# A change to a kernel

A Trainium2 kernel in raw Bass. Each change is traced through the code before it is run; then its result is given, and at the end why.

## The inputs

From the reference program:

~~~python
D_MODEL = 1024
BATCH = 1
SEQ = 256
DEPTH = 2
MEM_LEN = 256
Q_BLOCK = 128
RMS_EPS = 1e-6
SSM_WIDTH = D_MODEL // 2
SSM_GROUP = 16
SSM_GROUPS = SSM_WIDTH // SSM_GROUP
SSM_STATE = 64
SB_HEADS = 8
SB_HEAD_DIM = 64
SB_WIDTH = SB_HEADS * SB_HEAD_DIM
DA_HEADS = 4
DA_QK_DIM = 64
DA_V_DIM = 2 * DA_QK_DIM
DA_QK_WIDTH = DA_HEADS * 2 * DA_QK_DIM
DA_WIDTH = DA_HEADS * DA_V_DIM
ROT_DIM = DA_QK_DIM // 4
ROPE_THETA = 500000.0
N_BRANCH = 3
BRANCH_WIDTH = 512
XA_HEADS = 4
XA_HEAD_DIM = 128
XA_WIDTH = XA_HEADS * XA_HEAD_DIM
MLP_HIDDEN = 4 * D_MODEL
IN_SPLITS = (SSM_WIDTH, SB_WIDTH, SB_WIDTH, SB_WIDTH, DA_QK_WIDTH, DA_QK_WIDTH, DA_WIDTH, N_BRANCH * D_MODEL)
N_IN = sum(IN_SPLITS)
kernel_name = 'hybrid_s5_stickbreak_diffattn_gated'
~~~

The reference program's inputs, by name, type and shape:

~~~text
x: float32 [1, 256, 1024]
mem: float32 [1, 256, 1024]
positions: int32 [1, 256]
norm_mix: float32 [2, 1024]
w_in: float32 [2, 1024, 6656]
ssm_lam_re: float32 [2, 32, 64]
ssm_lam_im: float32 [2, 32, 64]
ssm_log_dt: float32 [2, 32]
ssm_b_re: float32 [2, 32, 64, 16]
ssm_b_im: float32 [2, 32, 64, 16]
ssm_c_re: float32 [2, 32, 16, 64]
ssm_c_im: float32 [2, 32, 16, 64]
ssm_d: float32 [2, 512]
ssm_w_glu: float32 [2, 512, 1024]
diff_lambda: float32 [2, 4, 64]
diff_subln: float32 [2, 128]
w_branch: float32 [2, 3, 512, 1024]
w_out: float32 [2, 1024, 1024]
norm_cross: float32 [2, 1024]
norm_mem: float32 [2, 1024]
w_xq: float32 [2, 1024, 512]
w_xkv: float32 [2, 1024, 1024]
w_xo: float32 [2, 512, 1024]
norm_mlp: float32 [2, 1024]
w_up: float32 [2, 1024, 4096]
w_down: float32 [2, 4096, 1024]
norm_final: float32 [1024]
~~~

## The kernel

This version passes the check below. Parts that the changes do not touch are left out, as marked.

~~~python
import math
from contextlib import ExitStack
import numpy as np
import concourse.bass as bass
from concourse import mybir
ALU = mybir.AluOpType
ACT = mybir.ActivationFunctionType
AX = mybir.AxisListType
F32 = mybir.dt.float32
F32R = mybir.dt.float32r
I32 = mybir.dt.int32
P = 128
DEPTH, D, T = 2, 1024, 256
NT = T // P
KD = D // P
BW = 512
KB = BW // P
HIDDEN = 4 * D
SB_HEADS, HD = 8, 64
DA_HEADS = 4
XA_HEADS = 4
ROT, ROT_HALF = 16, 8
ROPE_THETA = 500000.0
RMS_EPS = 1e-6
GROUPS, GC, STATES = 32, 16, 64
STILES = GROUPS * STATES // P
SSM_STEPS = STILES // 2
BIG, NEG = 3.0e38, -1.0e30
TWO_PI = 2 * math.pi
PI_HI = float(np.float32(6.28125))
PI_MID = float(np.float32(TWO_PI - 6.28125))
PI_LO = float(np.float32(TWO_PI - 6.28125 - float(np.float32(TWO_PI - 6.28125))))
PI_SAFE = float(np.nextafter(np.float32(math.pi), np.float32(0)))
ROUND = 1.5 * 2.0 ** 23
UW = 2048
RAW, HL = 2, 3
def pool_cols(u):
    return 1024 if u == 0 else 128 if 3 <= u < 10 else 640
R_MIX, R_CROSS, R_MEM, R_MLP, R_D, R_SUBLN, R_LRE, R_LIM, R_DT, R_END = 0, 8, 16, 24, 32, 36, 37, 53, 96, 112
def plan():
    units, name = [], {}
    def add(key, *u):
        name[key] = len(units)
        units.append(u)
    def wide(key, mat, kind, c0, n=2):
        for i in range(n):
            if kind == "T":
                add((key, i), mat, "T", KD, 256, 0, c0 + 256 * i)
            else:
                add((key, i), mat, "N", 4, 512, 4 * (i % 2), c0 + 512 * (i // 2))
# ... lines 51 to 70 left out
    def up(g):
        for i in range(2):
            add(("up", g, i), "w_up", "T", KD, 256, 0, 512 * g + 256 * i)
    def down(g):
        for cb in range(2):
            add(("down", g, cb), "w_down", "N", 4, 512, 4 * g, 512 * cb)
# ... lines 77 to 83 left out
UNITS, AT_UNIT = plan()
NU = len(UNITS)
# ... lines 86 to 88 left out
    def after(u, *stage):
        side[u].append(stage)
# ... lines 91 to 146 left out
SIDE = side_stages()
ACT_PREP_EARLY = set(range(0, 16)) | set(range(AT_UNIT["up", 0, 0], NU))
DVE_PREP_EARLY = set(range(0, 5)) | set(range(AT_UNIT["up", 0, 0], NU))
PREP_BEFORE_EVAC = set(range(AT_UNIT["up", 0, 0], NU))
_RANK = {"sb_p": 0, "da_p": 0, "sb_u": 1, "da_t": -1, "sb_s": 2, "da_s": 2, "da_o": -1, "da_n": 3, "ssm_in": 4, "ssm_rot": 5,
# ... lines 152 to 170 left out
def opens(key):
    if key[0] in ("sv", "dq", "dk", "dv", "xv"):
        return key[1] == 0
    if key[0] == "wout":
        return key[1] % 2 == 0
    if key[0] == "down":
        return key[1] == 0
    return True
def closes(key):
    if key[0] in ("sv", "dq", "dk", "dv", "xv"):
        return key[1] == 1
    if key[0] == "wout":
        return key[1] % 2 == 1
    if key[0] == "down":
        return key[1] == HIDDEN // 512 - 1
    return True
TURN_BANKS = ["X0", "X1", "A2", "A3"]
# ... lines 188 to 200 left out
KEYS = [None] * NU
for _k, _i in AT_UNIT.items():
    KEYS[_i] = _k
BANKS = ["A0", "A1", "A2", "A3", "T0", "T1", "X0", "X1"]
USES = {b: [] for b in BANKS}
# ... lines 206 to 212 left out
OWN_SIGNAL = ("ssm_out", "sb_p", "da_p")
FULLS = {b: [k for k in USES[b] if not (k in AT_UNIT or k == ("down",) or k[0] in OWN_SIGNAL)] for b in BANKS}
class Signal:
    def __init__(self, ctx, nc, name, per_layer, credit=0, step=1):
        self.sem = ctx.enter_context(nc.semaphore(name))
        self.name, self.per_layer, self.credit, self.step, self.made = name, per_layer, credit, step, 0
    def value(self, layer, n):
        return layer * (self.per_layer * self.step) + (n * self.step + self.credit)
class Steps:
    def __init__(self, order, layer=None):
        self.order, self.n, self.last, self.layer = order, 0, None, layer
    def mid(self):
        self.n += 1
        self.last = (self.order, self.n)
        return self.order, 1
    def sig(self, signal, n=None):
        signal.made += 1
        self.last = (signal.sem, signal.value(self.layer, signal.made if n is None else n))
        return signal.sem, 1
    def mark(self, milestones):
        milestones.n += 1
        self.last = (milestones.order, milestones.n)
        return milestones.order, 1
    def at(self, signal, n):
        return signal.sem, signal.value(self.layer, n)
    def mine(self):
        return self.last
def hybrid_trunk(nc, a, out):
    with ExitStack() as ctx:
        def sb(name, shape, dt=F32):
            return ctx.enter_context(nc.sbuf_tensor("s_" + name, shape, dt))
        def sem(name):
            return ctx.enter_context(nc.semaphore(name))
        def signal(name, per_layer, credit=0, step=1):
            s = Signal(ctx, nc, name, per_layer, credit, step)
            signals.append(s)
            return s
# ... lines 250 to 279 left out
        ident = sb("ident", [P, P])
# ... lines 281 to 286 left out
        small = sb("small", [P, 24, STILES])
        stat = sb("stat", [P, 64])
        rope = sb("rope", [P, 2, NT, ROT_HALF])
        lam_all = sb("lam_all", [P, 2, DEPTH])
# ... lines 291 to 305 left out
        def merged(cb):
            return (bT_hi[:, 0:4, :], bT_lo[:, 0:4, :]) if cb == 0 else (hT_hi[:, 4:8, :], hT_lo[:, 4:8, :])
        def macc(cb, j):
            return rot[:, cb, j, :]
# ... lines 310 to 312 left out
        bank = {b: ctx.enter_context(nc.psum_tensor("p_" + b, [P, 512], F32)) for b in BANKS}
# ... lines 314 to 325 left out
        norm_ss = signal("norm_ss", 3 * NT * 2)
# ... lines 327 to 343 left out
        NJ = NT * DA_HEADS
# ... lines 345 to 354 left out
        NUP = 2 * (HIDDEN // 512)
        sq_made, hid_hi, hid_ready = signal("sq_made", NUP), signal("hid_hi", NUP), signal("hid_ready", NUP)
        act_order, dve_order, pool_order = sem("act_order"), sem("dve_order"), sem("pool_order")
        x_landed, mem_landed, pos_landed, lam_landed = sem("x_landed"), sem("mem_landed"), sem("pos_landed"), sem("lam_landed")
        sp_held = sem("sp_held")
        nf_landed, stored = sem("nf_landed"), sem("stored")
        consts_made = sem("consts_made")
        pre_pe, pre_act, pre_dve = sem("pre_pe"), sem("pre_act"), sem("pre_dve")
        end_act, end_dve = sem("end_act"), sem("end_dve")
        def full_at(b, stage):
            return full[b], FULLS[b].index(stage) + 1
        def before(b, use):
            return free[b], USES[b].index(use)
        def freed(b, use):
            return free[b], USES[b].index(use) + 1
        def weight_src(u, l):
            mat, kind, kt, cols, k0, c0 = UNITS[u]
            m = a["w_branch"][l, mat[1]] if isinstance(mat, tuple) else a[mat][l]
            return m.rearrange("(k p) n -> p k n", p=P)[:, k0:k0 + kt, c0:c0 + cols]
        def wslot(tile, u):
            return tile[:, :].rearrange("p (k n) -> p k n", k=UNITS[u][2])
        def f32(ap):
            return ap.bitcast(F32)
        gain_row = {"mix": R_MIX, "cross": R_CROSS, "mlp": R_MLP}
        NORMS = ["mix", "cross", "mlp"]
        SS, R0, VV, TT, RSTD = (stat[:, 2 * i:2 * i + 2] for i in range(5))
        SS1, SS0V = stat[:, 36:38], stat[:, 38:40]
        r_row = tmp[:, 1, 0:T]
        dg = [tmp[:, 0, t * P:t * P + P] for t in range(NT)]
        DNB = [stat[:, 10 + 2 * i:12 + 2 * i] for i in range(2)]
        DMX = stat[:, 14:16]
        DRS = [stat[:, 16 + 2 * i:18 + 2 * i] for i in range(2)]
        DRR, DR2 = stat[:, 20:22], stat[:, 22:23]
        XRS = [stat[:, 24 + 2 * i:26 + 2 * i] for i in range(XA_HEADS)]
        XNB = [stat[:, 32 + 2 * i:34 + 2 * i] for i in range(XA_HEADS)]
        OSS, OR0, OVV, OTT, ORSTD = (stat[:, 40 + 4 * i:44 + 4 * i] for i in range(5))
        GSUB = stat[:, 60:61]
        XSCALE, DSCALE = float(P) ** -0.5, float(HD) ** -0.5
        DT, LD, TH, DECAY, KK, THR, THA, SIN, COS, LBR, LBI, DEN, T1, T2, FR, FI = (small[:, i, :] for i in range(16))
        ROPE_ANGLE = small[:, 23, :]
        def norm_input(which, half, t):
            if which == "mix":
                return free[f"A{2 * half + t}"], 0
            if which == "cross":
                return freed(f"A{2 * half + t}", ("wout", 2 * half))
            return freed(f"A{2 * (1 - half) + t}", ("xo", half))
        def x_part(t, key):
            cb = {"wout": lambda: key[1] // 2, "xo": lambda: key[1], "down": lambda: key[2]}[key[0]]()
            return x[:, t, 512 * cb:512 * cb + 512]
        block = ctx.enter_context(nc.Block())
        @block.sync
        def _(sp):
# ... lines 407 to 409 left out
            with sp.Fori(0, DEPTH) as l:
                st = Steps(None, l)
                def load(dst, src, landed):
                    landed.made += 1
                    sp.dma_start(dst, src).then_inc(landed.sem, 16)
                def load_unit(u):
                    sp.wait_ge(*st.at(hi_made, u - RAW + 1))
                    sp.sem_inc(sp_held, 1)
                    sp.wait_ge(*st.at(lo_made, u - RAW + 1))
                    sp.sem_inc(sp_held, 1)
                    sp.wait_ge(*st.at(lo_made_pool, u - RAW + 1))
                    sp.sem_inc(sp_held, 1)
                    load(wslot(raw[u % RAW], u), weight_src(u, l), raw_landed[u % RAW])
# ... lines 423 to 431 left out
                for u in range(1, NU):
                    load_unit(u)
                    if u == 4:
# ... lines 435 to 439 left out
                        for r, nm in enumerate(("ssm_c_re", "ssm_c_im")):
                            for half in range(2):
                                load(cN[:, r, :].rearrange("p (k h s) -> p k h s", h=2, s=STATES)[:, :, half, :],
                                     a[nm][l].rearrange("(k g) c s -> (g c) k s", g=8), mat_landed)
            sp.wait_ge(unit_done.sem, unit_done.value(DEPTH - 1, AT_UNIT["up", 2, 0]))
            sp.dma_start(uT[:, :, :].rearrange("p k n -> p (k n)"), a["norm_final"].partition_broadcast(P))\
              .then_inc(nf_landed, 16)
# ... lines 447 to 451 left out
        def _(pool):
# ... lines 453 to 456 left out
            nc.gpsimd.memset(prm[:, :], 0.0).then_inc(*cst.mid())
            nc.gpsimd.memset(ident[:, :], 0.0).then_inc(*cst.mid())
            nc.gpsimd.memset(tri[:, :], 1.0).then_inc(*cst.mid())
            nc.gpsimd.memset(ones[:, :], 1.0).then_inc(*cst.mid())
# ... lines 461 to 476 left out
            with pool.Fori(0, DEPTH) as l:
                st = Steps(pool_order, l)
                pool.sem_clear(pool_order)
                def tt(o, i0, i1, op=ALU.mult):
                    return nc.gpsimd.tensor_tensor(o, i0, i1, op)
                def prep(u):
                    pool.wait_ge(*st.at(hi_made, u + 1))
                    c = UW - pool_cols(u)
                    tt(w_lo[u % HL][:, c:], raw[u % RAW][:, c:], f32(w_hi[u % HL][:, c:]), ALU.subtract).then_inc(*st.sig(lo_made_pool))
                cur = [small[:, 16:18, :], small[:, 18:20, :]]
                def power(k):
# ... lines 488 to 500 left out
                    def part(i):
                        return ptmp[:, 128 * i:128 * i + STILES * n].rearrange("p (s n) -> p s n", n=n)
# ... lines 503 to 511 left out
                    pool.wait_ge(*st.mine())
                    tt(table[:, 0, :, n:2 * n], part(0), part(1), ALU.subtract).then_inc(*st.mid())
                    tt(table[:, 1, :, n:2 * n], part(2), part(3), ALU.add).then_inc(*st.mid())
                    if k < 7:
                        nxt = cur[(k + 1) % 2]
                        tt(nxt[:, 0, :], sq[0], sq[1], ALU.subtract).then_inc(*st.mid())
                        tt(nxt[:, 1, :], sq[2], sq[2], ALU.add).then_inc(*st.mid())
                    pool.wait_ge(*st.mine())
                def rotations(i):
# ... lines 521 to 527 left out
                    pool.wait_ge(*st.mine())
                    tt(o[0], o[0], pt, ALU.subtract).then_inc(*st.mid())
                    tt(o[1], ar, bi).then_inc(*st.mid())
                    pool.wait_ge(*st.mine())
# ... lines 532 to 534 left out
                def states_im(i):
                    cs, sn = rot[:, i % 2, 0, :], rot[:, i % 2, 1, :]
                    pool.wait_ge(*st.at(s_used, i))
                    pool.wait_ge(*st.at(v_ready, i + 1))
                    tt(s_re_im[:, 1, :], v_re_im[:, 0, :], sn).then_inc(*st.mid())
                    tt(ptmp[:, :], v_re_im[:, 1, :], cs).then_inc(*st.mid())
                    pool.wait_ge(*st.mine())
                    tt(s_re_im[:, 1, :], s_re_im[:, 1, :], ptmp[:, :], ALU.add).then_inc(*st.sig(s_im_ready))
                def rotate(w):
# ... lines 544 to 555 left out
                    pool.wait_ge(*st.mine())
                    tt(t1, t1, h[0], ALU.subtract).then_inc(*st.mid())
                    tt(t2, t2, h[1], ALU.add).then_inc(*st.sig(rope_done))
                for u in range(-1, NU):
# ... lines 560 to 573 left out
                            states_im(s[1])
                        elif s[0] == "rope":
                            rotate(s[1])
                pool.wait_ge(*st.mine())
        @block.scalar
        def _(act):
            def fn(o, i, f=ACT.Copy, **kw):
                return nc.scalar.activation(o, i, f, **kw)
            ast = Steps(pre_act)
            act.dma_start(att[:, 0:512], a["diff_lambda"].rearrange("l k n -> (l k n)").partition_broadcast(P))\
               .then_inc(lam_landed, 16)
            act.dma_start(stat[:, 62:64].bitcast(I32), a["positions"][0].rearrange("(t p) -> p t", p=P),
                          allow_slow_non_contiguous=True).then_inc(pos_landed, 16)
            act.preload_act_table_set("natural_log_exp_and_others")
            act.wait_ge(pre_dve, 1)
            act.wait_ge(mem_landed, 16)
            for t in range(NT):
                fn(memT[:, 4 * t:4 * t + 4, :].rearrange("p k n -> p (k n)"), xn[:, t, :], ACT.Square,
                        accum_out=SS[:, t:t + 1]).then_inc(*ast.mid())
                act.wait_ge(*ast.mine())
            fn(R0, SS, ACT.Ln, scale=1.0 / D, bias=eps[:, 0:1]).then_inc(*ast.mid())
            act.wait_ge(*ast.mine())
            fn(R0, R0, ACT.Exp, scale=-0.5).then_inc(*ast.mid())
            act.wait_ge(*ast.mine())
            act.wait_ge(pre_dve, 4)
            fn(stat[:, 28:32], stat[:, 24:28], ACT.Exp).then_inc(*ast.mid())
            act.wait_ge(*ast.mine())
            act.wait_ge(x_landed, 16)
            with act.Fori(0, DEPTH) as l:
                st = Steps(act_order, l)
                act.sem_clear(act_order)
                act.preload_act_table_set("natural_log_exp_and_others")
                def prep(u):
                    act.wait_ge(*st.at(raw_landed[u % RAW], u // RAW + 1))
                    act.wait_ge(*st.at(unit_done, u - HL + 1))
                    fn(w_hi[u % HL][:, :], raw[u % RAW][:, :]).then_inc(*st.sig(hi_made))
                def stats(which, half):
                    for t in range(NT):
                        act.wait_ge(*st.at(*norm_input(which, half, t)))
                        c = slice(512 * half, 512 * half + 512)
                        fn(squares[t], x[:, t, c], ACT.Square, accum_out=(SS1 if half else SS)[:, t:t + 1])\
                            .then_inc(*st.sig(norm_ss))
                    if half == 0 and which == "cross":
                        act.preload_act_table_set("natural_log_exp_and_others")
                    act.wait_ge(*st.mine())
                    if half == 0:
                        fn(SS0V, SS, ACT.Identity, scale=1.0 / D, bias=eps[:, 0:1]).then_inc(*st.mid())
                    else:
                        for t in range(NT):
                            fn(R0[:, t:t + 1], SS1[:, t:t + 1], ACT.Ln, scale=1.0 / D, bias=SS0V[:, t:t + 1])\
                                .then_inc(*st.mid())
                        act.wait_ge(*st.mine())
                        fn(R0, R0, ACT.Exp, scale=-0.5).then_inc(*st.sig(norm_r0))
                def norm(which):
                    if which == "mix":
                        act.wait_ge(*st.at(*freed("T0", ("params",))))
                    g = gain_row[which]
                    for j, b in enumerate(TURN_BANKS):
                        act.wait_ge(*st.at(*freed(b, ("turn_x", which, j // 2))))
                        for k in (2 * j, 2 * j + 1):
                            fn(hT_hi[:, k, :], h_buf[:, k, :], ACT.Identity,
                               scale=col[:, g + k:g + k + 1]).then_inc(*st.sig(norm_hi))
                def ssm_angle():
                    fn(DT, col[:, R_DT:R_DT + 16], ACT.Exp).then_inc(*st.sig(dt_ready))
                    act.wait_ge(*st.at(lam_dt, 1))
                    fn(DECAY, LD, ACT.Exp).then_inc(*st.sig(decay_ready))
                def ssm_cos():
                    act.wait_ge(*st.at(angle_ready, 1))
                    fn(THA, THR, ACT.Abs).then_inc(*st.mid())
                    fn(SIN, THR, ACT.Sin).then_inc(*st.mid())
                    act.wait_ge(*st.mine())
                    fn(COS, THA, ACT.Sin, scale=-1.0, bias=eps[:, 1:2]).then_inc(*st.sig(cs_ready))
                    rp = [rope[:, i, :, :].rearrange("p t j -> p (t j)") for i in (0, 1)]
                    fn(rp[0], ROPE_ANGLE, ACT.Abs).then_inc(*st.mid())
                    fn(rp[1], ROPE_ANGLE, ACT.Sin).then_inc(*st.mid())
                    act.wait_ge(*st.mine())
                    fn(rp[0], rp[0], ACT.Sin, scale=-1.0, bias=eps[:, 1:2]).then_inc(*st.mid())
                    act.preload_act_table_set("natural_log_exp_and_others")
# ... lines 652 to 657 left out
                    def take(o, bk, use, f=ACT.Copy, **kw):
                        act.wait_ge(*st.at(unit_done, u + 1))
                        fn(o, bank[bk][:, :], f, **kw).then_inc(*st.sig(*freed(bk, use)))
                    def flat(o):
                        return o.rearrange("p k n -> p (k n)")
# ... lines 663 to 817 left out
            for half in range(2):
                for t in range(NT):
                    b = f"A{2 * half + t}"
                    act.wait_ge(free[b].sem, free[b].value(DEPTH, 0))
                    if half:
                        act.wait_ge(end_act, 1 + t)
# ... lines 824 to 826 left out
            act.wait_ge(end_act, 4)
            fn(SS0V, SS, ACT.Identity, scale=1.0 / D, bias=eps[:, 0:1]).then_inc(end_act, 1)
            act.wait_ge(end_act, 5)
            for t in range(NT):
                fn(R0[:, t:t + 1], SS1[:, t:t + 1], ACT.Ln, scale=1.0 / D, bias=SS0V[:, t:t + 1]).then_inc(end_act, 1)
            act.wait_ge(end_act, 7)
            fn(R0, R0, ACT.Exp, scale=-0.5).then_inc(end_act, 1)
        @block.vector
        def _(dve):
            V = nc.vector
            def newton(c, r0, ss, n, v, t, r):
                V.tensor_scalar(v, ss, 1.0 / n, RMS_EPS, ALU.mult, ALU.add).then_inc(*c.mid())
                V.tensor_tensor(t, r0, r0, ALU.mult).then_inc(*c.mid())
                dve.wait_ge(*c.mine())
                V.tensor_tensor(t, t, v, ALU.mult).then_inc(*c.mid())
                dve.wait_ge(*c.mine())
                V.tensor_scalar(t, t, -0.5, 1.5, ALU.mult, ALU.add).then_inc(*c.mid())
                dve.wait_ge(*c.mine())
                V.tensor_tensor(r, r0, t, ALU.mult).then_inc(*c.mid())
                dve.wait_ge(*c.mine())
            def reduce_angle(c, th, k, o):
                V.tensor_scalar(k, th, 1.0 / TWO_PI, ROUND, ALU.mult, ALU.add).then_inc(*c.mid())
                dve.wait_ge(*c.mine())
                V.tensor_scalar(k, k, ROUND, None, ALU.subtract).then_inc(*c.mid())
                dve.wait_ge(*c.mine())
                V.scalar_tensor_tensor(out=o, in0=k, scalar=-PI_HI, in1=th, op0=ALU.mult, op1=ALU.add)\
                 .then_inc(*c.mid())
                dve.wait_ge(*c.mine())
                V.scalar_tensor_tensor(out=o, in0=k, scalar=-PI_MID, in1=o, op0=ALU.mult, op1=ALU.add)\
                 .then_inc(*c.mid())
                dve.wait_ge(*c.mine())
                V.scalar_tensor_tensor(out=o, in0=k, scalar=-PI_LO, in1=o, op0=ALU.mult, op1=ALU.add)\
                 .then_inc(*c.mid())
                dve.wait_ge(*c.mine())
            pst, mst = Steps(dve_order), Steps(pre_dve)
            V.memset(eps[:, 0:1], RMS_EPS).then_inc(*pst.mid())
            V.memset(eps[:, 1:2], math.pi / 2).then_inc(*pst.mid())
            V.memset(small[:, :, :], 0.0).then_inc(*pst.mark(mst))
            dve.wait_ge(*pst.mine())
            dve.wait_ge(consts_made, 12)
            dve.wait_ge(pre_act, 4)
            newton(pst, R0, SS, D, VV, TT, RSTD)
            for t in range(NT):
                V.tensor_scalar(dg[t], ident[:, :], RSTD[:, t:t + 1], None, ALU.mult).then_inc(*pst.mark(mst))
            dve.wait_ge(lam_landed, 16)
            lv = att[:, 0:512].rearrange("p (m b n) -> p m b n", b=2, n=HD)
            pr = att[:, 512:768].rearrange("p (m n) -> p m n", n=HD)
            V.tensor_tensor(pr, lv[:, :, 0, :], lv[:, :, 1, :], ALU.mult).then_inc(*pst.mid())
            dve.wait_ge(*pst.mine())
            V.tensor_reduce(stat[:, 24:28], pr, AX.X, ALU.add).then_inc(*pst.mark(mst))
            dve.wait_ge(pos_landed, 16)
            V.tensor_copy(stat[:, 10:12], stat[:, 62:64].bitcast(I32)).then_inc(*pst.mid())
            dve.wait_ge(*pst.mine())
            inv = (np.float32(ROPE_THETA) ** (-np.arange(0, ROT, 2, dtype=np.float32) / np.float32(ROT))).astype(np.float32)
            ang = small[:, 4, :].rearrange("p (t j) -> p t j", t=NT)
            for j in range(ROT_HALF):
                V.tensor_scalar(ang[:, :, j], stat[:, 10:12], float(inv[j]), None, ALU.mult).then_inc(*pst.mid())
            dve.wait_ge(*pst.mine())
            V.tensor_copy(small[:, 3, :], small[:, 4, :]).then_inc(*pst.mark(mst))
            dve.wait_ge(*pst.mine())
            reduce_angle(pst, small[:, 3, :], small[:, 4, :], ROPE_ANGLE)
            V.tensor_scalar(ROPE_ANGLE, ROPE_ANGLE, PI_SAFE, -PI_SAFE, ALU.min, ALU.max).then_inc(*pst.mark(mst))
            dve.wait_ge(pre_act, 5)
            for i in range(DEPTH):
                init = 0.8 - 0.6 * math.exp(-0.3 * i)
                e0, e1 = stat[:, 28 + 2 * i:29 + 2 * i], stat[:, 29 + 2 * i:30 + 2 * i]
                V.tensor_tensor(lam_all[:, 0, i:i + 1], e1, e0, ALU.subtract).then_inc(*pst.mid())
                dve.wait_ge(*pst.mine())
                V.tensor_scalar(lam_all[:, 0, i:i + 1], lam_all[:, 0, i:i + 1], init, None, ALU.subtract).then_inc(*pst.mid())
                V.memset(lam_all[:, 1, i:i + 1], 1.0 - init).then_inc(*pst.mid())
            dve.wait_ge(pre_pe, 1)
            V.tensor_copy(gmask[:, :], bank["A0"][:, 0:P]).then_inc(*pst.mark(mst))
            dve.wait_ge(pre_pe, 6)
            r_mem = tmp[:, 1, 0:T]
            V.tensor_copy(r_mem, bank["A1"][:, 0:T]).then_inc(*pst.mid())
            dve.wait_ge(*pst.mine())
            for j, b in enumerate(TURN_BANKS):
                V.tensor_tensor(memT[:, 2 * j:2 * j + 2, :], bank[b][:, :].rearrange("p (k n) -> p k n", k=2),
                                r_mem.unsqueeze(1).broadcast_to([P, 2, T]), ALU.mult).then_inc(*pst.mark(mst))
            dve.wait_ge(*pst.mine())
            dve.wait_ge(x_landed, 16)
            with dve.Fori(0, DEPTH) as l:
                st = Steps(dve_order, l)
                dve.sem_clear(dve_order)
                def tt(o, i0, i1, op=ALU.mult):
                    return V.tensor_tensor(o, i0, i1, op)
                def flat(o):
                    return o.rearrange("p k n -> p (k n)")
                def prep(u):
                    dve.wait_ge(*st.at(hi_made, u + 1))
                    c = UW - pool_cols(u)
                    tt(w_lo[u % HL][:, 0:c], raw[u % RAW][:, 0:c], f32(w_hi[u % HL][:, 0:c]), ALU.subtract).then_inc(*st.sig(lo_made))
                def spread():
                    dve.wait_ge(*st.at(prm_landed, 9))
                    V.tensor_copy(prm[R_DT:R_DT + 16, :].rearrange("p (g s) -> p g s", g=2),
                                         ldt[R_DT:R_DT + 16, :].unsqueeze(2).broadcast_to([16, 2, STATES])).then_inc(*st.sig(prm_spread))
                def params():
                    dve.wait_ge(*st.at(*full_at("T0", ("params",))))
                    V.tensor_copy(col[:, :], bank["T0"][:, 0:R_END]).then_inc(*st.sig(*freed("T0", ("params",))))
                    dve.wait_ge(*st.mine())
                    V.tensor_copy(lam[:, :], lam_all[:, :, bass.ds(l, 1)].rearrange("p a b -> p (a b)")).then_inc(*st.mid())
                    dve.wait_ge(*st.mine())
                    tt(GSUB, col[:, R_SUBLN:R_SUBLN + 1], lam[:, 1:2]).then_inc(*st.sig(prm_read))
                def stats(which):
# ... lines 931 to 936 left out
                    for t in range(NT):
                        V.scalar_tensor_tensor(out=TT[:, t:t + 1], in0=R0[:, t:t + 1], scalar=R0[:, t:t + 1],
                                               in1=VV[:, t:t + 1], op0=ALU.mult, op1=ALU.mult).then_inc(*st.mid())
                    dve.wait_ge(*st.mine())
                    V.tensor_scalar(TT, TT, -0.5, 1.5, ALU.mult, ALU.add).then_inc(*st.mid())
                    dve.wait_ge(*st.mine())
                    for t in range(NT):
# ... lines 944 to 964 left out
                def ssm_angle():
                    lre, lim = col[:, R_LRE:R_LRE + 16], col[:, R_LIM:R_LIM + 16]
                    dve.wait_ge(*st.at(dt_ready, 1))
                    tt(LD, lre, DT).then_inc(*st.mid())
                    tt(TH, lim, DT).then_inc(*st.sig(lam_dt))
                    dve.wait_ge(*st.mine())
                    reduce_angle(st, TH, KK, THR)
                    V.tensor_scalar(THR, THR, PI_SAFE, -PI_SAFE, ALU.min, ALU.max).then_inc(*st.sig(angle_ready))
                def ssm_f():
                    lre, lim = col[:, R_LRE:R_LRE + 16], col[:, R_LIM:R_LIM + 16]
# ... lines 975 to 979 left out
                    dve.wait_ge(*st.mine())
                    V.tensor_scalar(LBR, LBR, -1.0, None, ALU.add).then_inc(*st.mid())
                    tt(DEN, T1, T2, ALU.add).then_inc(*st.mid())
                    dve.wait_ge(*st.mine())
# ... lines 984 to 991 left out
                    dve.wait_ge(*st.mine())
                    tt(FI, T1, T2, ALU.subtract).then_inc(*st.mid())
                    dve.wait_ge(*st.mine())
                    tt(FR, FR, DEN).then_inc(*st.mid())
# ... lines 996 to 999 left out
                    def bb(i):
                        return b_raw[:, i, :].rearrange("p (i c) -> p i c", c=GC)
                    def prod(i):
                        return tmp[:, i, 0:256].rearrange("p (i c) -> p i c", c=GC)
                    def dup(t3):
                        return t3.unsqueeze(2).broadcast_to([P, STILES, 2, GC])
# ... lines 1006 to 1013 left out
                def ssm_bt():
                    for r, b in enumerate(("A0", "A1")):
                        dve.wait_ge(*st.at(*full_at(b, ("ssm_bt",))))
                        tt(bt[:, r, :, :], bank[b][:, :].rearrange("p (k n) -> p k n", n=P),
                                  gmask[:, :].unsqueeze(1).broadcast_to([P, 4, P])).then_inc(*st.sig(*freed(b, ("ssm_bt",))))
                def ssm_ct():
                    for r, b in enumerate(("A2", "A3")):
                        dve.wait_ge(*st.at(*full_at(b, ("ssm_ct",))))
                        for k in range(4):
                            ins = V.scalar_tensor_tensor(out=ct[:, r, k, :], in0=bank[b][:, k * P:k * P + P],
                                                         scalar=(-1.0 if r else 1.0), in1=gmaskT[:, :],
                                                         op0=ALU.mult, op1=ALU.mult)
                            ins.then_inc(*st.sig(*freed(b, ("ssm_ct",)))) if k == 3 else ins.then_inc(*st.mid())
                def ssm_in(i):
# ... lines 1028 to 1039 left out
                    tt(v_re_im[:, 0, :], v_re_im[:, 0, :], tmp[:, 1, :], ALU.add).then_inc(*st.mid())
                    tt(v_re_im[:, 1, :], v_re_im[:, 1, :], tmp[:, 0, :], ALU.subtract).then_inc(*st.mid())
                    dve.wait_ge(*st.mine())
                    for r in range(2):
# ... lines 1044 to 1048 left out
                def ssm_rot(i):
                    cs, sn = rot[:, i % 2, 0, :], rot[:, i % 2, 1, :]
                    dve.wait_ge(*st.at(s_used, i))
                    dve.wait_ge(*st.mine())
                    tt(s_re_im[:, 0, :], v_re_im[:, 0, :], cs).then_inc(*st.mid())
                    tt(tmp[:, 0, :], v_re_im[:, 1, :], sn).then_inc(*st.sig(rot_used))
                    dve.wait_ge(*st.mine())
                    tt(s_re_im[:, 0, :], s_re_im[:, 0, :], tmp[:, 0, :], ALU.subtract).then_inc(*st.sig(s_ready))
                def residual(key, banks):
                    dve.wait_ge(*st.at(unit_done, AT_UNIT[key] + 1))
                    for t, b in enumerate(banks):
                        use = ("down",) if key[0] == "down" else ("wout", key[1] - 1) if key[0] == "wout" else key
                        tt(x_part(t, key), x_part(t, key), bank[b][:, :], ALU.add).then_inc(*st.sig(*freed(b, use)))
                def evac(u):
# ... lines 1063 to 1067 left out
                    def take(o, bk, use):
                        dve.wait_ge(*st.at(unit_done, u + 1))
                        V.tensor_copy(o, bank[bk][:, :]).then_inc(*st.sig(*freed(bk, use)))
# ... lines 1071 to 1074 left out
                    elif key == ("glu", 0):
# ... lines 1076 to 1079 left out
                        for j in range(2):
                            dve.wait_ge(*st.at(glu_hi, j + 1))
                            tt(flat(hT_lo[:, 2 * j:2 * j + 2, :]), v_re_im[:, j, :],
                                      f32(flat(hT_hi[:, 2 * j:2 * j + 2, :])), ALU.subtract).then_inc(*st.sig(glu_ready))
                    elif kind == "branch":
                        cb, n = key[1:]
# ... lines 1086 to 1108 left out
                    elif kind == "up":
# ... lines 1110 to 1114 left out
                        tt(flat(bT_lo[:, k0:k0 + 2, :]), q_b[i], f32(flat(bT_hi[:, k0:k0 + 2, :])),
                                  ALU.subtract).then_inc(*st.sig(hid_ready))
                def stage(s):
                    kind = s[0]
# ... lines 1119 to 1136 left out
                    elif kind == "sb_s":
# ... lines 1138 to 1141 left out
                        z = z_b[h % 2]
                        tt(z[:, 0:T], bank["X0"][:, 0:T], mask_s, ALU.min).then_inc(*st.mid())
                        tt(z[:, T:384], bank["X0"][:, T:384], mask_s[:, 0:P], ALU.min).then_inc(*st.sig(*freed("X0", s)))
                    elif kind == "sb_u":
                        z = z_b[s[1] % 2]
                        dve.wait_ge(*st.at(*full_at("X1", s)))
                        tt(z, z, bank["X1"][:, 0:384], ALU.subtract).then_inc(*st.sig(*freed("X1", s)))
                    elif kind == "sb_p" and s[1] % 2:
                        k = s[1] // 2
                        dve.wait_ge(*st.at(sb_hi, k + 1))
                        tt(bT_lo[:, 4 + k, :], bank["A3"][:, 0:T], f32(bT_hi[:, 4 + k, :]), ALU.subtract).then_inc(*st.sig(*freed("A3", ("sb_p", s[1] - 1))))
                    elif kind == "da_s":
                        j = s[1]
# ... lines 1155 to 1159 left out
                        for c, b in enumerate(("X0", "X1")):
                            dve.wait_ge(*st.at(*full_at(b, s)))
                            tt(p[:, c, :], bank[b][:, 0:nk], mask_n[:, T - nk:T], ALU.min).then_inc(*st.sig(*freed(b, s)))
                        dve.wait_ge(*st.mine())
                        V.tensor_reduce(DMX, p, AX.X, ALU.max).then_inc(*st.mid())
                        dve.wait_ge(*st.mine())
                        V.tensor_scalar(DNB[j % 2], DMX, -DSCALE, None, ALU.mult).then_inc(*st.sig(dmax_ready))
                    elif kind == "da_n":
                        qt = s[1]
                        dve.wait_ge(*st.at(dap_done, DA_HEADS * (qt + 1)))
                        V.tensor_copy(o_b, bank["A3"][:, :]).then_inc(*st.sig(*freed("A3", ("da_p", DA_HEADS * qt))))
                    elif kind == "da_o":
                        qt = s[1]
                        dve.wait_ge(*st.at(da_hi, qt + 1))
                        V.scalar_tensor_tensor(
                            out=bT_lo[:, 8:12, qt * P:qt * P + P], in0=bank["X1"][:, :].rearrange("p (h n) -> p h n", n=P),
                            scalar=GSUB, in1=f32(bT_hi[:, 8:12, qt * P:qt * P + P]), op0=ALU.mult, op1=ALU.subtract).then_inc(*st.sig(*freed("X1", s)))
                    elif kind == "memg":
                        for k in range(KD):
                            dve.wait_ge(*st.at(mem_hi, k + 1))
                            V.scalar_tensor_tensor(out=bT_lo[:, 4 + k, :], in0=memT[:, k, :],
                                                          scalar=col[:, R_MEM + k:R_MEM + k + 1],
                                                          in1=f32(bT_hi[:, 4 + k, :]), op0=ALU.mult, op1=ALU.subtract).then_inc(*st.sig(mem_ready))
                    elif kind == "xa_s":
                        h = s[1]
                        b = stage_banks(s)[0]
                        dve.wait_ge(*st.at(*full_at(b, s)))
                        V.tensor_reduce(DMX, bank[b][:, :].rearrange("p (t n) -> p t n", t=NT), AX.X, ALU.max).then_inc(*st.mid())
                        dve.wait_ge(*st.mine())
                        V.tensor_scalar(XNB[h], DMX, -XSCALE, None, ALU.mult).then_inc(*st.sig(xmax_ready))
                        dve.wait_ge(*st.mine())
                    elif kind == "xa_w":
# ... lines 1192 to 1197 left out
                    elif kind == "xa_p":
                        h = s[1]
                        b = stage_banks(s)[0]
                        dve.wait_ge(*st.at(xo_hi, h + 1))
                        tt(bT_lo[:, h, :], bank[b][:, 0:T], f32(bT_hi[:, h, :]), ALU.subtract).then_inc(*st.sig(*freed(b, s)))
                def later(s):
                    kind = s[0]
# ... lines 1205 to 1209 left out
                    elif kind == "da_s":
# ... lines 1211 to 1216 left out
                        tt(DR2, DRR[:, 1:2], lam[:, 0:1]).then_inc(*st.mid())
                        V.tensor_scalar(p[:, 0, 0:nk], p[:, 0, 0:nk], DRR[:, 0:1], None, ALU.mult).then_inc(*st.mid())
                        dve.wait_ge(*st.mine())
                        V.scalar_tensor_tensor(out=p[:, 0, 0:nk], in0=p[:, 1, 0:nk], scalar=DR2,
# ... lines 1221 to 1240 left out
                    elif kind == "gelu":
                        gl = v_re_im[:, :, :].rearrange("p r (k n) -> p (r k) n", n=T)
                        for k in range(KB):
                            dve.wait_ge(*st.at(gelu_hi, k + 1))
                            tt(bT_lo[:, k, :], gl[:, k, :], f32(bT_hi[:, k, :]), ALU.subtract).then_inc(*st.sig(gelu_ready))
                for u in range(-1, NU):
                    nxt = list(range(HL)) if u < 0 else [u + HL] if u + HL < NU else []
# ... lines 1248 to 1276 left out
            for t in range(NT):
                V.scalar_tensor_tensor(out=TT[:, t:t + 1], in0=R0[:, t:t + 1], scalar=R0[:, t:t + 1],
                                       in1=VV[:, t:t + 1], op0=ALU.mult, op1=ALU.mult).then_inc(*est.mid())
            dve.wait_ge(*est.mine())
            V.tensor_scalar(TT, TT, -0.5, 1.5, ALU.mult, ALU.add).then_inc(*est.mid())
            dve.wait_ge(*est.mine())
            for t in range(NT):
                V.tensor_scalar(xn[:, t, :], xn[:, t, :], R0[:, t:t + 1], TT[:, t:t + 1], ALU.mult, ALU.mult)\
                 .then_inc(*est.mid())
        @block.tensor
        def _(pe):
            mm = nc.tensor.matmul
            def turn(o, i, n=P):
                return nc.tensor.transpose(o, i, ident[0:n, 0:n])
            pe.wait_ge(consts_made, 12)
            turn(bank["A0"][:, 0:P], gmaskT[:, :]).then_inc(pre_pe, 1)
            def turn_rows(b, j, src):
                for k in (0, 1):
                    for t in range(NT):
                        c = (2 * j + k) * P
                        ins = turn(bank[b][:, k * T + t * P:k * T + t * P + P], src[:, t, c:c + P])
                return ins
            pe.wait_ge(mem_landed, 16)
            for j, b in enumerate(TURN_BANKS):
                turn_rows(b, j, xn).then_inc(pre_pe, 1)
            pe.wait_ge(pre_dve, 3)
            for t in range(NT):
                ins = mm(bank["A1"][:, t * P:t * P + P], ones[:, :], dg[t], start=True, stop=True)
            ins.then_inc(pre_pe, 1)
            pe.wait_ge(pre_dve, 11)
            pe.wait_ge(x_landed, 16)
            with pe.Fori(0, DEPTH) as l:
                st = Steps(None, l)
                def three(o, lhi, llo, rhi, rlo, first, last, **kw):
                    mm(o, lhi, rhi, start=first, stop=False, **kw)
                    mm(o, lhi, rlo, start=False, stop=False, **kw)
                    return mm(o, llo, rhi, start=False, stop=last, **kw)
                def sources(key):
                    kind = key[0]
                    if kind in ("xk",):
                        return bT_hi, bT_lo, 4
                    if kind == "xv":
                        return bT_hi, bT_lo, 4 + 4 * key[1]
                    if kind == "glu":
                        return bT_hi, bT_lo, 0
                    if kind == "branch":
                        return {0: (hT_hi, hT_lo, 0), 1: (bT_hi, bT_lo, 4), 2: (bT_hi, bT_lo, 8)}[key[2]]
                    if kind == "wout":
                        return (bT_hi, bT_lo, 0) if key[1] % 2 == 0 else (hT_hi, hT_lo, 4)
                    if kind == "xo":
                        return bT_hi, bT_lo, 0
                    if kind == "down":
                        return bT_hi, bT_lo, 4 * (key[1] % 2)
                    return hT_hi, hT_lo, 4 * (key[1] % 2) if kind in ("sv", "dq", "dk", "dv") else 0
# ... lines 1331 to 1553 left out
_INS = ["x", "mem", "positions", "norm_mix", "w_in", "ssm_lam_re", "ssm_lam_im", "ssm_log_dt", "ssm_b_re", "ssm_b_im",
        "ssm_c_re", "ssm_c_im", "ssm_d", "ssm_w_glu", "diff_lambda", "diff_subln", "w_branch", "w_out", "norm_cross",
        "norm_mem", "w_xq", "w_xkv", "w_xo", "norm_mlp", "w_up", "w_down", "norm_final"]
def kernel(**inputs):
# ... lines 1558 to 1562 left out
    for name in _INS:
        v = _np.ascontiguousarray(inputs[name])
        arrays[f"in_{name}"] = v
        args[name] = nc.dram_tensor(f"in_{name}", v.shape, mybir.dt.from_np(v.dtype), kind="ExternalInput").ap()
    out = nc.dram_tensor("out_0", (1, T, D), F32, kind="ExternalOutput").ap()
# ... lines 1568 to 1571 left out
~~~

## The check

Each version is built for the chip and then run in the instruction-level simulator with its race detector on. The run must end, and the outputs must be finite and agree with the reference within bounds. A version can fail by a data race, a semaphore race, a deadlock, NaN or inf, wrong values, a read of memory that it has not written, or a refusal by the build. The simulator fills memory that was never written with NaN and refuses most reads of bytes that still belong to an earlier tile. The race detector takes semaphore waits and drains, with what follows from them, as order. Queue order serves between TensorE's matmuls and transposes, except in the row-tile case below; on another engine it does not order a compute instruction's write after an earlier compute instruction's read, whatever the distance. It also counts as data races, when nothing orders them, two engines on one PSUM bank and 32-partition quadrant, reads included; two matmuls from different row tiles of one tiling mode into one bank and quadrant; and two Pool instructions in which different Q7 cores both read or both write the same 16 partitions, the cores being counted from each operand's start partition. A wait on an engine's compute instruction covers its earlier compute instructions. Most reads of SBUF or PSUM bytes last written under another tensor's name are refused, padding included.

## Change 1, to the kernel above

~~~diff
--- before.py
+++ after.py
@@ -595,10 +595,11 @@
             act.wait_ge(*ast.mine())
             fn(R0, R0, ACT.Exp, scale=-0.5).then_inc(*ast.mid())
             act.wait_ge(*ast.mine())
-            act.wait_ge(pre_dve, 4)
+            act.wait_ge(pre_dve, 2)
             fn(stat[:, 28:32], stat[:, 24:28], ACT.Exp).then_inc(*ast.mid())
             act.wait_ge(*ast.mine())
             act.wait_ge(x_landed, 16)
+            act.wait_ge(pre_dve, 4)
             with act.Fori(0, DEPTH) as l:
                 st = Steps(act_order, l)
                 act.sem_clear(act_order)
@@ -863,37 +864,17 @@
             V.memset(eps[:, 1:2], math.pi / 2).then_inc(*pst.mid())
             V.memset(small[:, :, :], 0.0).then_inc(*pst.mark(mst))
             dve.wait_ge(*pst.mine())
-            dve.wait_ge(consts_made, 12)
-            dve.wait_ge(pre_act, 4)
-            newton(pst, R0, SS, D, VV, TT, RSTD)
-            for t in range(NT):
-                V.tensor_scalar(dg[t], ident[:, :], RSTD[:, t:t + 1], None, ALU.mult).then_inc(*pst.mark(mst))
             dve.wait_ge(lam_landed, 16)
             lv = att[:, 0:512].rearrange("p (m b n) -> p m b n", b=2, n=HD)
             pr = att[:, 512:768].rearrange("p (m n) -> p m n", n=HD)
             V.tensor_tensor(pr, lv[:, :, 0, :], lv[:, :, 1, :], ALU.mult).then_inc(*pst.mid())
             dve.wait_ge(*pst.mine())
             V.tensor_reduce(stat[:, 24:28], pr, AX.X, ALU.add).then_inc(*pst.mark(mst))
-            dve.wait_ge(pos_landed, 16)
-            V.tensor_copy(stat[:, 10:12], stat[:, 62:64].bitcast(I32)).then_inc(*pst.mid())
-            dve.wait_ge(*pst.mine())
-            inv = (np.float32(ROPE_THETA) ** (-np.arange(0, ROT, 2, dtype=np.float32) / np.float32(ROT))).astype(np.float32)
-            ang = small[:, 4, :].rearrange("p (t j) -> p t j", t=NT)
-            for j in range(ROT_HALF):
-                V.tensor_scalar(ang[:, :, j], stat[:, 10:12], float(inv[j]), None, ALU.mult).then_inc(*pst.mid())
-            dve.wait_ge(*pst.mine())
-            V.tensor_copy(small[:, 3, :], small[:, 4, :]).then_inc(*pst.mark(mst))
-            dve.wait_ge(*pst.mine())
-            reduce_angle(pst, small[:, 3, :], small[:, 4, :], ROPE_ANGLE)
-            V.tensor_scalar(ROPE_ANGLE, ROPE_ANGLE, PI_SAFE, -PI_SAFE, ALU.min, ALU.max).then_inc(*pst.mark(mst))
-            dve.wait_ge(pre_act, 5)
-            for i in range(DEPTH):
-                init = 0.8 - 0.6 * math.exp(-0.3 * i)
-                e0, e1 = stat[:, 28 + 2 * i:29 + 2 * i], stat[:, 29 + 2 * i:30 + 2 * i]
-                V.tensor_tensor(lam_all[:, 0, i:i + 1], e1, e0, ALU.subtract).then_inc(*pst.mid())
-                dve.wait_ge(*pst.mine())
-                V.tensor_scalar(lam_all[:, 0, i:i + 1], lam_all[:, 0, i:i + 1], init, None, ALU.subtract).then_inc(*pst.mid())
-                V.memset(lam_all[:, 1, i:i + 1], 1.0 - init).then_inc(*pst.mid())
+            dve.wait_ge(consts_made, 12)
+            dve.wait_ge(pre_act, 4)
+            newton(pst, R0, SS, D, VV, TT, RSTD)
+            for t in range(NT):
+                V.tensor_scalar(dg[t], ident[:, :], RSTD[:, t:t + 1], None, ALU.mult).then_inc(*pst.mark(mst))
             dve.wait_ge(pre_pe, 1)
             V.tensor_copy(gmask[:, :], bank["A0"][:, 0:P]).then_inc(*pst.mark(mst))
             dve.wait_ge(pre_pe, 6)
@@ -903,6 +884,26 @@
             for j, b in enumerate(TURN_BANKS):
                 V.tensor_tensor(memT[:, 2 * j:2 * j + 2, :], bank[b][:, :].rearrange("p (k n) -> p k n", k=2),
                                 r_mem.unsqueeze(1).broadcast_to([P, 2, T]), ALU.mult).then_inc(*pst.mark(mst))
+            dve.wait_ge(pos_landed, 16)
+            V.tensor_copy(stat[:, 10:12], stat[:, 62:64].bitcast(I32)).then_inc(*pst.mid())
+            dve.wait_ge(*pst.mine())
+            inv = (np.float32(ROPE_THETA) ** (-np.arange(0, ROT, 2, dtype=np.float32) / np.float32(ROT))).astype(np.float32)
+            ang = small[:, 4, :].rearrange("p (t j) -> p t j", t=NT)
+            for j in range(ROT_HALF):
+                V.tensor_scalar(ang[:, :, j], stat[:, 10:12], float(inv[j]), None, ALU.mult).then_inc(*pst.mid())
+            dve.wait_ge(*pst.mine())
+            V.tensor_copy(small[:, 3, :], small[:, 4, :]).then_inc(*pst.mid())
+            dve.wait_ge(*pst.mine())
+            reduce_angle(pst, small[:, 3, :], small[:, 4, :], ROPE_ANGLE)
+            V.tensor_scalar(ROPE_ANGLE, ROPE_ANGLE, PI_SAFE, -PI_SAFE, ALU.min, ALU.max).then_inc(*pst.mid())
+            dve.wait_ge(pre_act, 5)
+            for i in range(DEPTH):
+                init = 0.8 - 0.6 * math.exp(-0.3 * i)
+                e0, e1 = stat[:, 28 + 2 * i:29 + 2 * i], stat[:, 29 + 2 * i:30 + 2 * i]
+                V.tensor_tensor(lam_all[:, 0, i:i + 1], e1, e0, ALU.subtract).then_inc(*pst.mid())
+                dve.wait_ge(*pst.mine())
+                V.tensor_scalar(lam_all[:, 0, i:i + 1], lam_all[:, 0, i:i + 1], init, None, ALU.subtract).then_inc(*pst.mid())
+                V.memset(lam_all[:, 1, i:i + 1], 1.0 - init).then_inc(*pst.mid())
             dve.wait_ge(*pst.mine())
             dve.wait_ge(x_landed, 16)
             with dve.Fori(0, DEPTH) as l:
@@ -1299,11 +1300,11 @@
             pe.wait_ge(mem_landed, 16)
             for j, b in enumerate(TURN_BANKS):
                 turn_rows(b, j, xn).then_inc(pre_pe, 1)
-            pe.wait_ge(pre_dve, 3)
+            pe.wait_ge(pre_dve, 4)
             for t in range(NT):
                 ins = mm(bank["A1"][:, t * P:t * P + P], ones[:, :], dg[t], start=True, stop=True)
             ins.then_inc(pre_pe, 1)
-            pe.wait_ge(pre_dve, 11)
+            pe.wait_ge(pre_dve, 9)
             pe.wait_ge(x_landed, 16)
             with pe.Fori(0, DEPTH) as l:
                 st = Steps(None, l)
~~~

### Trace

1. Hunks in order.
 - ACT preamble: the lambda `Exp` waits `pre_dve` 2 instead of 4. A `pre_dve` 4 wait is added before the layer loop.
 - DVE preamble: `newton` and the `dg` marks move behind the lambda product and reduce. The positions, rope and `lam_all` block leaves this place.
 - DVE after `memT`: that block reappears, with two `mark(mst)` turned into `mid()`. It touches `stat[:, 10:12]`, `small` rows 3, 4 and 23, and `lam_all`.
 - PE: `pre_dve` waits go 3→4 and 11→9.

2. Milestone numbers. `mark` increments `pre_dve` and advances `mst.n`; `mid` advances only `dve_order`.
 - Before: `small` 1, `dg` 2 and 3, reduce 4, copy 5, clip 6, `gmask` 7, `memT` 8 to 11.
 - After: `small` 1, reduce 2, `dg[0]` 3, `dg[1]` 4, `gmask` 5, `memT` 6, 7, 8, 9.
 - ACT's 1 and 2, ACT's and PE's 4, and PE's 9 all name the intended instruction. Only DVE increments in the printed lines, so no other increment can meet them.

3. Does the new order form a cycle? DVE after mark 1 needs `lam_landed` 16, from a DMA that ACT issues first. Reduce gives mark 2.
 DVE then needs `consts_made` 12 and `pre_act` 4. ACT's four mids are two `Square`, `Ln` and `Exp`; they need only `pre_dve` 1 and `mem_landed`. Marks 3 and 4 follow.
 PE has issued its `turn` (1) and four `turn_rows` (5), passes 4, and gives `pre_pe` 6. DVE's waits on 1 and 6 pass. The later `pre_act` 5 comes from the lambda `Exp`, which needs only mark 2. No cycle appears.

4. Does ACT's `Exp` at 2 read complete data? `V.tensor_reduce(stat[:, 24:28], ...)` is mark 2, and its input `pr` is waited on by `pst.mine()` before it. The output `stat[:, 28:32]` is disjoint from newton's columns 0:10. The read is ordered by the semaphore.

5. In the loop ACT's `stats` rewrites `SS` and `R0`, which `newton` reads. Could that overtake newton? The old wait at 4 covered newton, `dg` and reduce. Mark 2 alone would not cover newton, but `act.wait_ge(pre_dve, 4)` now stands before `act.Fori`, and mark 4 follows newton and reduce. The covered set is the same as before.

6. The waits that travel with the blocks.
 - `newton` keeps `consts_made` and `pre_act` 4 directly ahead; its last `wait_ge(*c.mine())` covers `RSTD` before `dg`.
 - `memT` holds ACT's square outputs as scratch; DVE writes it after `pre_act` 4 still.
 - `r_mem` is `tmp[:, 1, 0:T]`, `dg` is `tmp[:, 0, ...]`; the moved block uses neither.

7. The moved block, run through. `stat[:, 10:12]` is written after `pos_landed` 16 and waited on. The eight `ang` columns write `small` row 4, then a wait. The copy to row 3 is now `mid()`, so `mine()` returns its `dve_order` value and waits on it. Only then does `reduce_angle` overwrite row 4 as `k`. Every step of `reduce_angle` ends with a wait, so the in-place clip reads finished data. For `i` = 0 and 1, `e0` and `e1` are columns 28, 29 and 30, 31, after `pre_act` 5. The in-place subtract has its wait.

8. Is the boundary into the DVE loop still safe? `dve.wait_ge(*pst.mine())` formerly named `pre_dve` 11. It now names the last `lam_all` memset, at the full `dve_order` count, which covers the `memT` instructions before it. `dve.sem_clear(dve_order)` therefore follows every preamble increment. `params` reading `lam_all` follows too.

9. PE may now enter its loop while DVE still does rope. Does DVE share a bank then? The moved block has no PSUM operand. Mark 9 is the last read of `A3`, and covers `A0`, `A1`, `X0`, `X1` and `A2`, so PE may refill them.

10. The old 11 also gave other engines order after the rope work through PE. ACT reads `ROPE_ANGLE` in `ssm_cos` behind `angle_ready`, signalled by DVE inside its loop, after step 8's wait. ACT's `DECAY` write to row 3 waits for `lam_dt`, also from that loop. Pool's `cur` uses rows 16 to 19, which the block leaves alone. Printed users are ordered.

11. Pool's preamble and SP's first lines are left out; a `pre_dve` wait there cannot be seen.

12. Weighing: no fault was met. The riskiest access is ACT's in-loop rewrite of `SS` and `R0` against newton, closed by `act.wait_ge(pre_dve, 4)`. The renumbering is consistent at every printed waiter. The forecast is a pass, with the unseen Pool and SP lines as the remaining risk.

Verdict before the run: it passes the check (chance of passing: 91 in 100).

### Result

The version passed the check.

## Why change 1 passed

A near version failed with a data race:

~~~text
RaceCondition: Single-core race (core 0)
READ(s_stat) without proper synchronization with prior op WRITE(s_stat) which is Activation instruction #8, but this READ is only synchronized with Activation instructions through #6.
Prior Instruction I-1911 : ACT Activation wait:S[A0_free]>=R[Activation_tmp_1908] out=[dt.float32@s_att_set+2048:[[2560, 128], [1, 512]], dt.float32@s_stat_set:[[64, 128], [1, 1]]] in=[dt.float32@s_x_set:[[2048, 128], [1, 512]], 0, 1, 0] func=ActivationFunctionType.Square  update:S[norm_ss]++1
[cut]
~~~

From that version to this one (the hunks that bear on the fault; 2 others are left out):

~~~diff
--- before.py
+++ after.py
@@ -600,4 +600,5 @@
             act.wait_ge(*ast.mine())
             act.wait_ge(x_landed, 16)
+            act.wait_ge(pre_dve, 4)
             with act.Fori(0, DEPTH) as l:
                 st = Steps(act_order, l)
@@ -870,16 +871,4 @@
             dve.wait_ge(*pst.mine())
             V.tensor_reduce(stat[:, 24:28], pr, AX.X, ALU.add).then_inc(*pst.mark(mst))
-            dve.wait_ge(pos_landed, 16)
-            V.tensor_copy(stat[:, 10:12], stat[:, 62:64].bitcast(I32)).then_inc(*pst.mid())
-            dve.wait_ge(*pst.mine())
-            inv = (np.float32(ROPE_THETA) ** (-np.arange(0, ROT, 2, dtype=np.float32) / np.float32(ROT))).astype(np.float32)
-            ang = small[:, 4, :].rearrange("p (t j) -> p t j", t=NT)
-            for j in range(ROT_HALF):
-                V.tensor_scalar(ang[:, :, j], stat[:, 10:12], float(inv[j]), None, ALU.mult).then_inc(*pst.mid())
-            dve.wait_ge(*pst.mine())
-            V.tensor_copy(small[:, 3, :], small[:, 4, :]).then_inc(*pst.mark(mst))
-            dve.wait_ge(*pst.mine())
-            reduce_angle(pst, small[:, 3, :], small[:, 4, :], ROPE_ANGLE)
-            V.tensor_scalar(ROPE_ANGLE, ROPE_ANGLE, PI_SAFE, -PI_SAFE, ALU.min, ALU.max).then_inc(*pst.mark(mst))
             dve.wait_ge(consts_made, 12)
             dve.wait_ge(pre_act, 4)
~~~

In the unchanged kernel, `act.wait_ge(pre_dve, 4)` before the lambda `Exp` also held ACT out of its layer loop until the reduce, which followed `newton` and both `dg` marks. The change moves the reduce ahead of `newton` and lets that `Exp` pass at 2, so this wait no longer covers `newton`.

The loop's first work is `stats`. Its `Square` writes `accum_out` into `SS[:, t:t + 1]`, the bytes `newton` reads through `ss`. For "mix" its own wait is on an `A` bank, which in the first layer says nothing about DVE's preamble.

What holds it is the added `act.wait_ge(pre_dve, 4)` before `act.Fori`. With the rope block moved away and its marks made `mid()`, mark 4 is `dg[1]`, issued after `newton`'s last wait.

The near version lacked that line, and its marks 3 and 4 were the rope copy and clip. Its message names an in-loop `Square` waiting on `A0_free`, updating `norm_ss` and writing column 0 of `s_stat`. The reader is cut; likely it is `newton`'s read of `SS`, ordered only by `pre_act` 4. Adding the wait to that version without moving the rope block would have named the clip, not `newton` (not run).

The deciding rule, that the race detector takes semaphore waits as order, comes from the check's text.

On a chip. No chip run of this version is shown, and a pass in the simulator leaves that open.

The trace in hindsight. Step 5 decided it: it named ACT's in-loop rewrite of `SS` and `R0` against `newton`, and closed it with the new wait at mark 4, the place where the near version failed. The mark recount in step 2 holds: 1 `small`, 2 reduce, 3 and 4 `dg`, 5 `gmask`, 6 to 9 `memT`. The message also shows the in-loop `Square` writing into `att`, at `+2048` in a unit that is not stated; the trace does not mention it, but if it meets `pr`, the wait at 2 already covers that reduce. Step 11's doubt about the unprinted Pool and SP lines is settled for the simulator by the pass. Step 10 speaks for printed users alone; any unprinted users of `rope` and `small` it leaves open.

To carry over. When a preamble reduction is moved ahead and a wait is lowered to match, list what else the old wait kept apart, here a later loop's rewrite of `SS`, and check that a renumbered wait still names an instruction after the last reader.
